# A change to a kernel

A Trainium2 kernel in raw Bass. Each change is traced through the code before it is run; then its result is given, and at the end why.

## The inputs

From the reference program:

~~~python
D_MODEL = 1024
BATCH = 1
SEQ = 1024
DEPTH = 2
RET_HEADS = 4
RET_DK = 128
RET_DV = 256
RET_CHUNK = 128
RET_THETA = 10000.0
DIL_HEADS = 8
DIL_HD = 64
DIL_PAIRS = ((128, 1), (512, 4), (2048, 16))
DIL_BLOCK = 128
ROPE_THETA = 500000.0
ROPE_DIMS = DIL_HD // 4
GDN_HEADS = 8
GDN_DK = 128
GDN_DV = 128
GDN_CHUNK = 64
GDN_CONV = 4
D_FF = 2816
FFN_CONV = 3
DN_ALPHA = (2.0 * DEPTH) ** 0.25
DN_BETA = (8.0 * DEPTH) ** -0.25
EPS = 1e-5
N_EVEN = (DEPTH + 1) // 2
N_ODD = DEPTH // 2
RET_QK_W = RET_HEADS * RET_DK
RET_V_W = RET_HEADS * RET_DV
DIL_W = DIL_HEADS * DIL_HD
EV_IN = 2 * RET_QK_W + 2 * RET_V_W + 3 * DIL_W
EV_MIX = RET_V_W + DIL_W
GDN_W = GDN_HEADS * GDN_DK
OD_IN = 4 * GDN_W + 2 * GDN_HEADS
kernel_name = "hybrid_retention_dilated_gdn_deepnorm"
F32 = jnp.float32
_drawn_inputs = setup_inputs
def setup_inputs(seed: int = 0) -> dict:
    key = jax.random.key(seed)
    ks = jax.random.split(key, 20)
    nrm = lambda kk, shape, scale: jax.random.normal(kk, shape, F32) * scale
    x = nrm(ks[0], (BATCH, SEQ, D_MODEL), 1.0)
    start = jax.random.randint(ks[1], (BATCH, 1), 0, 4096, dtype=jnp.int32)
    positions = start + jnp.arange(SEQ, dtype=jnp.int32)[None, :]
    ev_w_in = nrm(ks[2], (N_EVEN, D_MODEL, EV_IN), D_MODEL ** -0.5)
    ev_w_out = nrm(ks[3], (N_EVEN, EV_MIX, D_MODEL), EV_MIX ** -0.5 * DN_BETA)
    od_w_in = nrm(ks[4], (N_ODD, D_MODEL, OD_IN), D_MODEL ** -0.5)
    od_conv_w = nrm(ks[5], (N_ODD, GDN_CONV, 3 * GDN_W), GDN_CONV ** -0.5)
    od_a_log = jnp.log(jax.random.uniform(ks[6], (N_ODD, GDN_HEADS), F32, 1.0, 16.0))
    dt = jnp.exp(jax.random.uniform(ks[7], (N_ODD, GDN_HEADS), F32, math.log(1e-3), math.log(1e-1)))
    od_dt_bias = dt + jnp.log(-jnp.expm1(-dt))
    od_norm_w = 1.0 + nrm(ks[8], (N_ODD, GDN_DV), 0.02)
    od_w_out = nrm(ks[9], (N_ODD, GDN_W, D_MODEL), GDN_W ** -0.5 * DN_BETA)
    ffn_w_up = nrm(ks[10], (DEPTH, D_MODEL, 2 * D_FF), D_MODEL ** -0.5)
    ffn_conv_w = nrm(ks[11], (DEPTH, FFN_CONV, 2 * D_FF), FFN_CONV ** -0.5)
    ffn_conv_b = nrm(ks[12], (DEPTH, 2 * D_FF), 0.01)
    ffn_w_down = nrm(ks[13], (DEPTH, D_FF, D_MODEL), D_FF ** -0.5 * DN_BETA)
    ln1_g = 1.0 + nrm(ks[14], (DEPTH, D_MODEL), 0.02)
    ln1_b = nrm(ks[15], (DEPTH, D_MODEL), 0.01)
    ln2_g = 1.0 + nrm(ks[16], (DEPTH, D_MODEL), 0.02)
    ln2_b = nrm(ks[17], (DEPTH, D_MODEL), 0.01)
    return {"x": x, "positions": positions, "ev_w_in": ev_w_in, "ev_w_out": ev_w_out,
            "od_w_in": od_w_in, "od_conv_w": od_conv_w, "od_a_log": od_a_log,
            "od_dt_bias": od_dt_bias, "od_norm_w": od_norm_w, "od_w_out": od_w_out,
            "ffn_w_up": ffn_w_up, "ffn_conv_w": ffn_conv_w, "ffn_conv_b": ffn_conv_b,
            "ffn_w_down": ffn_w_down, "ln1_g": ln1_g, "ln1_b": ln1_b,
            "ln2_g": ln2_g, "ln2_b": ln2_b}
def setup_inputs(seed=0):
    import zlib
    import numpy as np
    out = dict(_drawn_inputs(seed))
    spreads = {}
    factors = {'od_norm_w': 24.525, 'ffn_conv_b': 8.0, 'ln1_b': 3.571, 'ln2_b': 3.768}
    for name, (base, spread) in spreads.items():
        noise = np.random.default_rng([zlib.crc32(name.encode()), seed]).standard_normal(out[name].shape)
        drawn = base * np.exp(spread * noise) if base else spread * noise
        out[name] = __import__('jax').numpy.asarray(drawn.astype(out[name].dtype))
    for name, factor in factors.items():
        out[name] = (out[name] * factor).astype(out[name].dtype)
    return out
~~~

## The kernel

This version passes the check below. Parts that the changes do not touch are left out, as marked.

~~~python
from contextlib import ExitStack
import numpy as np
import concourse.bass as bass
import concourse.mybir as mybir
from concourse.alu_op_type import AluOpType as ALU
P = 128
SEQ = 1024
D = 1024
TT = SEQ // P
KD = D // P
NB = 512
HALF_T = TT // 2
HALF = SEQ // 2
# ... lines 14 to 42 left out
    def sem(self, name):
        self.sems.append(self.nc.alloc_semaphore(name=f"{self.prefix}_{name}"))
        return self.sems[-1]
# ... lines 46 to 54 left out
class Beside:
    def __init__(self, **steps):
        self.steps = steps
    def run(self, name, eng):
        if name in self.steps:
            self.steps[name](eng)
class Ahead:
    def __init__(self, sc, name, place, cuts, sources, n_in):
        self.place, self.sources = place, sources
        self.w_in = [sc.sem(f"{name}_w_in{s}") for s in range(n_in)]
# ... lines 65 to 68 left out
    def load(self, sp):
        width = 2 * D // len(self.sources)
        for i, source in enumerate(self.sources):
            sp.dma_start(self.place[2][:, i * width:(i + 1) * width], source).then_inc(self.w_in[i], 16)
    def split_hi(self, act):
        hi, lo, raw = self.place
        for sem in self.w_in[:len(self.sources)]:
# ... lines 76 to 98 left out
class OpeningWeights:
    def __init__(self, top, name, place, w):
        self.hi, self.lo, self.raw = (part.rearrange("p (k n) -> p k n", n=HALF) for part in place)
        self.w = w
        self.w_in = [top.sem(f"{name}_w_open{s}") for s in range(2)]
        self.w_hi_done, self.w_lo_done = top.sem(f"{name}_w_hi_done"), top.sem(f"{name}_w_lo_done")
    def load(self, sp):
        for s in range(2):
            sp.dma_start(self.raw[:, 2 * s:2 * s + 2], self.w[:, 2 * s:2 * s + 2, 0:HALF]).then_inc(self.w_in[s], 16)
    def split_hi(self, act):
        for s in range(2):
            act.wait_ge(self.w_in[s], 16)
            act.copy(self.hi[:, 2 * s:2 * s + 2], self.raw[:, 2 * s:2 * s + 2]).then_inc(self.w_hi_done, 1)
    def split_lo(self, dve):
        for s in range(2):
            cut = slice(2 * s, 2 * s + 2)
            dve.wait_ge(self.w_hi_done, s + 1)
            dve.tensor_tensor(self.lo[:, cut], self.raw[:, cut], f32(self.hi[:, cut]), ALU.subtract).then_inc(self.w_lo_done, 1)
# ... lines 117 to 133 left out
class Late:
# ... lines 135 to 184 left out
    def wait_hi_copied(self, eng):
        eng.wait_ge(self.hi_copied, TT - self.FIRST)
    def wait_copied(self, eng):
        eng.wait_ge(self.raw_copied, TT - self.FIRST)
# ... lines 189 to 193 left out
    def wait_stored(self, eng):
        eng.wait_ge(self.stored, 32)
# ... lines 196 to 271 left out
def project_tokens(nc, name, xhi, xlo, w, n_tiles, out, x_dram=None, beside=None, func=ACT.Copy,
                   stored=None, first=None, places=None):
    with ExitStack() as ctx:
        sc = Scope(nc, ctx, name)
# ... lines 276 to 284 left out
        w_in = first.w_in if first else [sc.sem(f"w_in{s}") for s in range(2)]
# ... lines 286 to 292 left out
        KH = KD // 2
# ... lines 294 to 305 left out
        def _(sp):
            def load_w(n, s):
                sp.wait_ge(lo_ready, KD * n + KH * (s + 1))
                sp.dma_start(w_raw[:, s * KH:(s + 1) * KH, :],
                             w[ds(n, 1), :, s * KH:(s + 1) * KH, :].rearrange("a p k n -> p (a k) n")
                             ).then_inc(w_in[s], 16)
# ... lines 312 to 328 left out
        def _(act):
# ... lines 330 to 335 left out
            def split_hi(n, with_x=False, done=0):
                for k in range(done, KD):
                    if k % KH == 0:
                        act.wait_ge(w_in[k // KH], 16 * n + 16)
# ... lines 340 to 427 left out
def project_pairs(nc, name, xhi, xlo, w, n_tiles, out, x_dram, beside, stored, chunk, factor, cos, sin, ident):
    KH = KD // 2
# ... lines 430 to 432 left out
    with ExitStack() as ctx:
        sc = Scope(nc, ctx, name)
# ... lines 435 to 443 left out
        w_in = [sc.sem(f"w_in{b}") for b in range(4)]
# ... lines 445 to 477 left out
        def _(sp):
            def load_w(n, s, place, b):
                sp.dma_start(place, w[n, :, s * KH:(s + 1) * KH, :]).then_inc(w_in[b], 16)
# ... lines 481 to 584 left out
        def _(act):
# ... lines 586 to 593 left out
            def split_hi(g, i):
# ... lines 595 to 599 left out
                if i < 2:
                    act.wait_ge(w_in[i], 16 * (g + 2))
                elif i == 6:
                    act.wait_ge(w_in[3], 16 * (g + 1))
# ... lines 604 to 622 left out
            for k in range(KD):
                if k % KH == 0:
                    act.wait_ge(w_in[k // KH], 16)
# ... lines 626 to 641 left out
            for g in range(GROUPS):
                for i in range(ORDER):
                    if i < ORDER - 1:
                        split_hi(g, i + 1)
                    elif g + 1 < GROUPS:
# ... lines 647 to 654 left out
        def _(dve):
# ... lines 656 to 677 left out
            def first_sums(g):
                for b in range(2, 4):
                    dve.wait_ge(w_in[b], 16 * (g + 1))
# ... lines 681 to 689 left out
            def add(g, i):
                p = ORDER * g + i
                for t in range(HALF_T):
                    if i == 1:
                        kept, made, side = stage, ORDER * g + 1, 1
                        dve.wait_ge(copied, 4 * HALF_T * g + t + 1)
                    elif i == 4:
                        kept, made, side = stage, ORDER * g + 3, 3
                        dve.wait_ge(copied, 4 * HALF_T * g + 2 * HALF_T + t + 1)
                    else:
                        kept, made, side = u2, ORDER * g + 5, 5
                        dve.wait_ge(copied, 4 * HALF_T * g + HALF_T + t + 1)
                    dve.wait_ge(prod_done, HALF_T * made + t + 1)
                    dve.tensor_tensor(kept[:, t], kept[:, t], banks(g, side)[:, t], ALU.add).then_inc(added, 1)
# ... lines 704 to 720 left out
            for g in range(GROUPS):
                for i in range(ORDER):
                    if i < ORDER - 1:
                        split_lo(g, i + 1)
                    elif g + 1 < GROUPS:
# ... lines 726 to 748 left out
def ffn_up(nc, kept, xhi, xlo, x_raw, w_raw, w, taps_dram, h_dram, h_stored, first, places, following, rows, ident, late=None):
    KH = KD // 2
# ... lines 751 to 753 left out
    with ExitStack() as ctx:
        sc = Scope(nc, ctx, kept.prefix + "_tiles")
        c, conv, h = (x_raw[:, 2 * n:2 * n + 2] for n in range(3))
        sums = x_raw[:, 6:8].rearrange("p a (k n) -> p (a k) n", n=P).rearrange("p (i k) n -> p i k n", k=KH)
        taps = kept.sbuf("taps", [P, KF, 2, FFN_CONV + 1])
        kept.sbuf("align", [P, 16])
# ... lines 760 to 765 left out
        first_in, first_hi, first_lo = first.w_in[0], first.hi_ready, first.lo_ready
# ... lines 767 to 777 left out
        c11_done, c12_done, c21_done, c22_done = (kept.sem(f"c{e}_done") for e in (11, 12, 21, 22))
        tap_done = kept.sem("tap_done")
        tap_added = kept.sem("tap_added")
        gate_done = kept.sem("gate_done")
        up_done = kept.sem("up_done")
        h_done = kept.sem("h_done")
# ... lines 784 to 810 left out
        def last_tap(act, j, g):
            if j < PLAIN:
                act.wait_ge(evicted, 2 * j + g + 1)
            elif g == 0:
# ... lines 815 to 1165 left out
def project_out(nc, name, a, k_tiles, w, resid, gain, bias, ident, out, hi=None, place=None,
                first=None, following=None, rows=None, a_stored=None, lead=None, raw=None, spread=False, more=None):
    with ExitStack() as ctx:
        sc = Scope(nc, ctx, name)
# ... lines 1170 to 1196 left out
        w_in = first.w_in if first else [sc.sem(f"w_in{s}") for s in range(2)]
# ... lines 1198 to 1234 left out
        def raws(e):
# ... lines 1236 to 1242 left out
            return a_from, w_raw[:, e // 2], a_landed, w_in[e // 2], 16 * (2 * KP - ENDING // 2 + 1)
# ... lines 1244 to 1248 left out
        def wait_finished(eng, t):
            if beside(t):
                eng.wait_ge(finished[1], besides.index(t) + 1)
            else:
                eng.wait_ge(finished[0], in_turn(t))
# ... lines 1254 to 1257 left out
        def _(sp):
# ... lines 1259 to 1261 left out
            def load(step, k, s, hf):
                sp.wait_ge(lo_ready, 2 * step + 2)
                sp.dma_start(w_raw[:, s], w[ds(k, 1)].rearrange("a p n -> (a p) n")).then_inc(w_in[s], 16)
# ... lines 1265 to 1269 left out
            if rows:
                for s in range(2):
                    sp.wait_ge(lo_ready, 7 + s)
                    sp.wait_ge(a_stored[s], 16 * (KP - 1))
# ... lines 1274 to 1283 left out
            if rows:
                for s in range(2):
                    sp.wait_ge(a_stored[s], 16 * KP)
# ... lines 1287 to 1309 left out
        def _(act):
# ... lines 1311 to 1316 left out
            for hf in range(2):
                with act.Fori(1 if first and hf == 0 else 0, KP - hf * ENDING // 2) as i:
                    for s in range(2):
# ... lines 1320 to 1324 left out
                        act.wait_ge(w_in[s], 16 * (hf * KP + i) + 16)
# ... lines 1326 to 1430 left out
        def _(dve):
# ... lines 1432 to 1462 left out
                dve.tensor_scalar(rstd[:, t], mean_var[:, t, 1:2], EPS, None, ALU.add).then_inc(rstd_ready, 1)
            def centre(t):
                dve.wait_ge(moments, t + 1)
                dve.scalar_tensor_tensor(out=y[:, t], in0=y[:, t], scalar=mean_var[:, t, 0:1], in1=gain_b[:],
                                         op0=ALU.subtract, op1=ALU.mult).then_inc(centred, 1)
            def finish(t):
                dve.wait_ge(centred, in_turn(t))
                dve.wait_ge(rstd_done, t + 1)
                dve.scalar_tensor_tensor(out=y[:, t], in0=y[:, t], scalar=rstd[:, t], in1=bias_b[:],
                                         op0=ALU.mult, op1=ALU.add).then_inc(finished[0], 1)
            if lead:
                lead.run("vector", dve)
            if first and not rows:
                for s in range(2):
                    dve.wait_ge(hi_ready, s + 3)
                    dve.tensor_tensor(a_lo[:, s], a_part(s, s, 0), f32(a_hi[:, s]), ALU.subtract).then_inc(lo_ready, 1)
            with dve.Fori(1 if first else 0, KP) as i:
                for s in range(2):
                    split_lo(0, 2 * i + s, s)
            split_lo(1, 0, 0)
            dve.wait_ge(resid_in, 16 * TT)
            dve.wait_ge(affine_in, 32)
            for t in range(HALF_T):
                add_resid(t)
            for k in range(1, PEELED):
                split_lo(1, k, k % 2)
                if k <= 2:
                    tile_moments(2 * k - 2)
                    tile_moments(2 * k - 1)
                elif k <= 2 + HALF_T:
                    centre(k - 3)
                    finish(k - 3)
            if KP - ENDING // 2 > PEELED // 2:
                with dve.Fori(PEELED // 2, KP - ENDING // 2) as i:
                    for s in range(2):
                        split_lo(1, 2 * i + s, s)
            for e in range(ENDING):
                split_lo_ending(e)
            if following:
                following.split_lo(dve)
            if spread or more:
                for t in range(HALF_T, OWN):
                    add_resid(t)
                    tile_moments(t)
                    centre(t)
                    finish(t)
            else:
                add_resid(HALF_T)
                for t in range(HALF_T, TT):
                    if t + 1 < TT:
                        add_resid(t + 1)
                    tile_moments(t)
                for t in range(HALF_T, TT):
                    if not beside(t):
                        centre(t)
                        finish(t)
        @block.gpsimd
        def _(pool):
            pool.wait_ge(power_set, 1)
            for t in range(OWN):
                pool.wait_ge(rstd_ready, t + 1)
                pool.tensor_tensor(rstd[:, t], rstd[:, t], power[:], ALU.pow).then_inc(rstd_done, 1)
                if beside(t):
                    i = besides.index(t)
                    pool.wait_ge(rstd_done, t + 1)
                    pool.tensor_tensor(shift[:, i], mean_var[:, t, 0:1], rstd[:, t], ALU.mult).then_inc(shifted, 1)
                    pool.wait_ge(shifted, i + 1)
                    pool.tensor_scalar(shift[:, i], shift[:, i], -1.0, None, ALU.mult).then_inc(nmr_done, 1)
            pool.wait_ge(affine_in, 32)
            for i, t in enumerate(besides):
                pool.wait_ge(normed, i + 1)
                pool.tensor_tensor(y[:, t], y[:, t], gain_b[:], ALU.mult).then_inc(scaled, 1)
                pool.wait_ge(scaled, i + 1)
                pool.tensor_tensor(y[:, t], y[:, t], bias_b[:], ALU.add).then_inc(finished[1], 1)
        if more:
            return Late(y, gain_b, bias_b, stats, mean_var, rstd, power, ident, out, hi, raw, sums(TT - 1))
def project_blocks(nc, name, w, resid, gain, bias, out, one, first, rows, a_stored, lead, lent):
    KH = KF // 2
    BLOCKS = (KH + 1) // 2
# ... lines 1542 to 1547 stand in the diff
        a_kept = sc.sbuf("a_kept", [P, KH, HALF])
        w_kept = sc.sbuf("w_kept", [P, KH, HALF])
        a_raw = sc.sbuf("a_raw", [P, KH, HALF])
        hi_own, lo_own = (sc.sbuf(f"{part}_own", [P, 2 * D], F32R) for part in ("hi", "lo"))
        y = sc.sbuf("y", [P, TT, D])
        stats = sc.sbuf("stats", [P, TT, 2, 6])
        mean_var = sc.sbuf("mean_var", [P, TT, 2])
# ... lines 1555 to 1564 stand in the diff
        a_hi_done, a_lo_done, w_hi_done, w_lo_done = rows.a_hi_done, rows.a_lo_done, first.w_hi_done, first.w_lo_done
        a_sum, w_sum = sc.sem("a_sum"), sc.sem("w_sum")
        used = sc.sem("used")
        tile_done = sc.sem("tile_done")
        added = sc.sem("added")
        stats_done, moments = sc.sem("stats_done"), sc.sem("moments")
        rstd_ready, rstd_done = sc.sem("rstd_ready"), sc.sem("rstd_done")
        centred, finished = sc.sem("centred"), sc.sem("finished")
        stored = sc.sem("stored")
        dram = rows.dram
        LEFT, RIGHT = slice(0, NB), slice(NB, 2 * NB)
        FIRST_TOKS, LAST_TOKS = slice(0, HALF), slice(HALF, SEQ)
        def block(c):
            i, s = divmod(c, BLOCKS)
            return (s - 1) % BLOCKS if i == P3 else s
        def size(j):
            return min(2, KH - 2 * j)
# ... lines 1582 to 1588 stand in the diff
        def slot(c):
            s = c % 4
            if s < 2:
                cut = slice(2 * s, 2 * s + 2)
                return rows.hi[:, cut], rows.lo[:, cut], first.hi[:, cut], first.lo[:, cut]
            hi, lo = (part.rearrange("p (x k n) -> p x k n", x=2, n=HALF) for part in (one[:2] if s == 2 else (hi_own, lo_own)))
            return hi[:, 0], lo[:, 0], hi[:, 1], lo[:, 1]
        def a_source(c):
            i, j = c // BLOCKS, block(c)
            return kept(a_raw if i in (P4, P5, P2) else a_kept, j)
        def w_source(c):
            i, j = c // BLOCKS, block(c)
            return kept(w_kept, j) if i in (P1, P6) else ring(ring_of(c), j)
        def tile(n, t):
# ... lines 1603 to 1609 stand in the diff
            def load_a_kept(j):
                sp.dma_start(kept(a_kept, j), dram[:, 2 * j:2 * j + size(j), LAST_TOKS]).then_inc(a_kept_in[j], 16)
            def load_w_kept(j):
                sp.dma_start(kept(w_kept, j), w[:, 2 * j:2 * j + size(j), LEFT]).then_inc(w_kept_in[j], 16)
            def load_a(use, j):
                if use == 1:
                    sp.wait_ge(a_sum, j + 1)
                if use > 1:
                    sp.wait_ge(a_lo_done, BLOCKS * (P4 if use == 2 else P5) + j + 1)
                k = 2 * j + (0, KH, 0, KH)[use]
# ... lines 1620 to 1631 stand in the diff
                    n, s = divmod(q - 2 * BLOCKS, BLOCKS)
# ... lines 1633 to 1639 stand in the diff
                load_a_kept(j)
                load_w_kept(j)
            for j in range(2):
                load_a_kept(j)
                load_a(0, j)
            lead.run("sync", sp)
            for j in range(2):
                load_ring(2 * j)
                load_ring(2 * j + 1)
                load_w_kept(j)
            for j in range(2, BLOCKS):
# ... lines 1651 to 1675 stand in the diff
                sp.dma_start(out[t * P:(t + 1) * P, :], y[:, t]).then_inc(stored, 16)
            sp.wait_ge(stored, 16 * TT)
        @code.scalar
        def _(act):
            def split_a(c):
                i, j = c // BLOCKS, block(c)
                if c >= 4:
                    act.wait_ge(used, c - 3)
                if i == P1:
                    act.wait_ge(a_kept_in[j], 16)
                elif i in (P4, P2):
                    act.wait_ge(a_in[j], 32 if i == P4 else 64)
                else:
                    act.wait_ge(a_sum, BLOCKS * (P7, P6, P5, P3).index(i) + j + 1)
                act.copy(slot(c)[0][:, 0:size(j)], a_source(c)).then_inc(a_hi_done, 1)
            def split_w(c):
                i, j = c // BLOCKS, block(c)
                if i == P1:
                    act.wait_ge(w_kept_in[j], 16)
                elif i in (P7, P6):
                    act.wait_ge(w_sum, 2 * j + (1 if i == P7 else 2))
                elif i in (P4, P5):
                    act.wait_ge(w_sum, 2 * BLOCKS + BLOCKS * (P4, P5).index(i) + j + 1)
                else:
                    wait_ring(act, ring_of(c))
                act.copy(slot(c)[2][:, 0:size(j)], w_source(c)).then_inc(w_hi_done, 1)
            lead.run("scalar", act)
            for c in range(2, CHUNKS):
                split_a(c)
                split_w(c)
        @code.tensor
        def _(pe):
            def bank(i, t):
                return acc[:, 0 if i in (P1, P6, P5, P3) else 1, t]
            def ready(c):
                pe.wait_ge(a_lo_done, c + 1)
                pe.wait_ge(w_lo_done, c + 1)
            def room(i, t):
                if i >= 2:
                    pe.wait_ge(added, HALF_T * (i - 2) + t + 1)
            def step(c, k, t):
                i, s = divmod(c, BLOCKS)
                ah, al, wh, wl = (part[:, k] for part in slot(c))
                opens = i in (P1, P7, P2)
                tok = slice(t * P, (t + 1) * P)
                begins = opens and s == 0 and k == 0
                ends = s == BLOCKS - 1 and k == size(block(c)) - 1
                pe.matmul(bank(i, t), ah[:, tok], wh, start=begins, stop=False, skip_group_check=not opens)
                pe.matmul(bank(i, t), ah[:, tok], wl, start=False, stop=False, skip_group_check=not opens)
                return pe.matmul(bank(i, t), al[:, tok], wh, start=False, stop=ends, skip_group_check=not opens)
            for c in range(CHUNKS - ENDING):
                ready(c)
                for k in range(size(block(c))):
                    for t in range(HALF_T):
                        if c % BLOCKS == 0 and k == 0:
                            room(c // BLOCKS, t)
                        mm = step(c, k, t)
                mm.then_inc(used, 1)
            for t in range(HALF_T):
                for c in range(CHUNKS - ENDING, CHUNKS):
                    if t == 0:
                        ready(c)
                    for k in range(size(block(c))):
                        mm = step(c, k, t)
                mm.then_inc(tile_done, 1)
        @code.vector
        def _(dve):
            dve.memset(power[:], -0.5).then_inc(power_set, 1)
            def sum_a(i, j):
                n = (P7, P6, P5, P2).index(i)
                if i == P7:
                    dve.wait_ge(a_kept_in[j], 16)
                if n > 0:
                    dve.wait_ge(a_sum, BLOCKS * (n - 1) + j + 1)
                dve.wait_ge(a_in[j], 16 * (n + 1))
                of, held = kept(a_kept, j), kept(a_raw, j)
                if i == P7:
                    if j > 1:
                        dve.wait_ge(a_lo_done, BLOCKS * P1 + j + 1)
                    dve.tensor_tensor(of, of, held, ALU.subtract).then_inc(a_sum, 1)
                elif i == P6:
                    dve.wait_ge(a_lo_done, BLOCKS * P7 + j + 1)
                    dve.tensor_tensor(of, held, of, ALU.subtract).then_inc(a_sum, 1)
                elif i == P5:
# ... lines 1760 to 1765 stand in the diff
                dve.tensor_tensor(al, a_source(c), f32(ah), ALU.subtract).then_inc(a_lo_done, 1)
                dve.wait_ge(w_hi_done, c + 1)
                dve.tensor_tensor(wl, w_source(c), f32(wh), ALU.subtract).then_inc(w_lo_done, 1)
            def add(n, t):
                if n == P3:
                    dve.wait_ge(tile_done, t + 1)
                else:
                    dve.wait_ge(used, BLOCKS * (n + 1))
                if n == P1:
                    dve.wait_ge(left_in, 16 * HALF_T)
                if n == P7:
                    dve.wait_ge(whole_in, 16 * HALF_T)
                if n == P3:
                    dve.wait_ge(right_in, 16 * HALF_T)
                total = acc[:, 0 if n in (P1, P6, P5, P3) else 1, t]
                if n in (P4, P5, P2):
                    dve.wait_ge(added, HALF_T * {P4: P6, P5: P7, P2: P1}[n] + t + 1)
                    dve.tensor_tensor(tile(n, t), tile(n, t), total, ALU.add).then_inc(added, 1)
                else:
                    dve.scalar_tensor_tensor(out=tile(n, t), in0=tile(n, t), scalar=DN_ALPHA, in1=total,
                                             op0=ALU.mult, op1=ALU.add).then_inc(added, 1)
            def half_stats(t, b):
                dve.bn_stats(stats[:, t, b], y[:, t, b * NB:(b + 1) * NB]).then_inc(stats_done, 1)
            def tile_moments(t, count):
                dve.wait_ge(stats_done, count)
                dve.bn_aggr(mean_var[:, t], stats[:, t].rearrange("p b c -> p (b c)")).then_inc(moments, 1)
                dve.wait_ge(moments, t + 1)
                dve.tensor_scalar(rstd[:, t], mean_var[:, t, 1:2], EPS, None, ALU.add).then_inc(rstd_ready, 1)
            def centre(t):
                dve.wait_ge(moments, t + 1)
                dve.scalar_tensor_tensor(out=y[:, t], in0=y[:, t], scalar=mean_var[:, t, 0:1], in1=gain_b,
                                         op0=ALU.subtract, op1=ALU.mult).then_inc(centred, 1)
            def finish(t):
                dve.wait_ge(centred, t + 1)
                dve.wait_ge(rstd_done, t + 1)
                dve.scalar_tensor_tensor(out=y[:, t], in0=y[:, t], scalar=rstd[:, t], in1=bias_b,
                                         op0=ALU.mult, op1=ALU.add).then_inc(finished, 1)
            lead.run("vector", dve)
            for c in range(2, CHUNKS):
                i, s = divmod(c, BLOCKS)
# ... lines 1806 to 1811 stand in the diff
                if i > P1 and s in (3, 4):
                    for t in (2 * s - 6, 2 * s - 5):
                        add(i - 1, t)
                if c in (BLOCKS * P3 - 1, BLOCKS * P3):
                    early = 0 if c < BLOCKS * P3 else 2
                    for t in (early, early + 1):
                        dve.wait_ge(added, HALF_T * P5 + t + 1)
                        for b in range(2):
                            half_stats(t, b)
                        tile_moments(t, 2 * t + 2)
                if c in (BLOCKS * P3 + 1, BLOCKS * P3 + 2):
                    if c == BLOCKS * P3 + 1:
                        dve.wait_ge(affine_in, 32)
                    centre(c - BLOCKS * P3 - 1)
                    finish(c - BLOCKS * P3 - 1)
            for t in range(2, HALF_T):
                centre(t)
                finish(t)
            for t in range(HALF_T):
                dve.wait_ge(added, HALF_T * P2 + t + 1)
                half_stats(HALF_T + t, 0)
            for t in range(HALF_T, TT):
                add(P3, t - HALF_T)
                dve.wait_ge(added, HALF_T * (P3 - 1) + t + 1)
                half_stats(t, 1)
                tile_moments(t, 2 * HALF_T + t + 1)
                centre(t)
# ... lines 1839 to 1859 stand in the diff
                pool.tensor_tensor(rstd[:, t], rstd[:, t], power[:], ALU.pow).then_inc(rstd_done, 1)
def project_heads(nc, name, a, w, resid, gain, bias, ident, out, hi, raw, place, first, following, held, a_held):
    ENDING = 4
    STEPS = 2 * KD - ENDING
    EARLY, OWN = Late.FIRST, TT - 1
    PLACE = (0, 0, 0, 1, 0, 1)
    with ExitStack() as ctx:
        sc = Scope(nc, ctx, name)
        w_raw = sc.sbuf("w_raw", [P, 2, D])
        w_hi, w_lo = (part.rearrange("p (s n) -> p s n", s=2) for part in place[:2])
        w_held_hi, w_held_lo = held
        a_held_hi, a_held_lo = a_held
        a_hi = sc.sbuf("a_hi", [P, 2, HALF], F32R)
        a_lo = sc.sbuf("a_lo", [P, 2, HALF], F32R)
        y = sc.sbuf("y", [P, TT, D])
        gain_b = sc.sbuf("gain_b", [P, D])
        bias_b = sc.sbuf("bias_b", [P, D])
        stats = sc.sbuf("stats", [P, TT, 2, 6])
        mean_var = sc.sbuf("mean_var", [P, TT, 2])
        rstd = sc.sbuf("rstd", [P, TT, 1])
        power = sc.sbuf("power", [P, 1])
        acc = sc.psum("acc", [P, HALF_T, 2, NB])
        w_in = [sc.sem(f"w_in{s}") for s in range(2)]
        resid_in = sc.sem("resid_in")
        affine_in = sc.sem("affine_in")
        power_set = sc.sem("power_set")
        a_hi_done, a_lo_done = sc.sem("a_hi_done"), sc.sem("a_lo_done")
        w_hi_done, w_lo_done = sc.sem("w_hi_done"), sc.sem("w_lo_done")
        held_hi_done, held_lo_done = sc.sem("held_hi_done"), sc.sem("held_lo_done")
        step_done = sc.sem("step_done")
        tile_done = sc.sem("tile_done")
        summed = sc.sem("summed")
        stats_done = sc.sem("stats_done")
        moments = sc.sem("moments")
        rstd_ready, rstd_done = sc.sem("rstd_ready"), sc.sem("rstd_done")
        centred, finished = sc.sem("centred"), sc.sem("finished")
        turned, raw_copied = sc.sem("turned"), sc.sem("raw_copied")
        stored = sc.sem("stored")
        loads = [2, 3, 4, 5, 6, 7, 0, 1, 2, 3]
        def sums(t):
            return acc[:, t % HALF_T].rearrange("p b n -> p (b n)")
        def turned_ps(t):
            return sums(PLACE[t]).rearrange("p (k t) -> p k t", t=P)
        def half(step):
            return slice(0, HALF) if step < KD else slice(HALF, SEQ)
        def weights(step):
            k = step % KD
            if k >= ENDING:
                return w_held_hi[:, k - ENDING], w_held_lo[:, k - ENDING]
            return w_hi[:, k % 2], w_lo[:, k % 2]
        block = ctx.enter_context(nc.Block())
        @block.sync
        def _(sp):
            def load_w(i):
                if i >= 2:
                    sp.wait_ge(w_lo_done, i - 1)
                sp.dma_start(w_raw[:, i % 2], w[loads[i]]).then_inc(w_in[i % 2], 16)
            load_w(0)
            load_w(1)
            for t in range(2):
                sp.dma_start(y[:, t], resid[t * P:(t + 1) * P, :]).then_inc(resid_in, 16)
            for i in range(2, 5):
                load_w(i)
                for t in (2 * i - 2, 2 * i - 1):
                    sp.dma_start(y[:, t], resid[t * P:(t + 1) * P, :]).then_inc(resid_in, 16)
            sp.dma_start(gain_b[:], gain.broadcast_to([P, D])).then_inc(affine_in, 16)
            sp.dma_start(bias_b[:], bias.broadcast_to([P, D])).then_inc(affine_in, 16)
            following.load(sp)
            for i in range(5, len(loads)):
                load_w(i)
            for t in range(OWN - 1):
                sp.wait_ge(finished, t + 1)
                sp.dma_start(out[t * P:(t + 1) * P, :], y[:, t]).then_inc(stored, 16)
            sp.wait_ge(stored, 16 * (OWN - 1))
        @block.scalar
        def _(act):
            def split_a(step):
                if step == KD + 1:
                    act.wait_ge(tile_done, HALF_T)
                elif step >= 2:
                    act.wait_ge(step_done, step - 1 if step < KD + 1 else step - 2)
                act.copy(a_hi[:, step % 2], a[:, step % KD, half(step)]).then_inc(a_hi_done, 1)
            def split_w(step):
                i = step - 2
                act.wait_ge(w_in[i % 2], 16 * (i // 2 + 1))
# ... lines 1945 to 1961 left out
        def _(pe):
            keep_busy(pe, acc[:, HALF_T - 1, 1, 0:P], ident, 8)
            def operands_ready(step):
# ... lines 1965 to 1967 left out
                else:
                    pe.wait_ge(w_lo_done, step - 1)
# ... lines 1970 to 2021 left out
        def _(dve):
# ... lines 2023 to 2027 left out
            def split_w(step):
                i = step - 2
                dve.wait_ge(w_hi_done, i + 1)
                dve.tensor_tensor(weights(step)[1], w_raw[:, i % 2], f32(weights(step)[0]), ALU.subtract).then_inc(w_lo_done, 1)
# ... lines 2032 to 2151 left out
def by_pairs(eng, body):
    with eng.Fori(0, TT // 2 - 1) as i:
# ... lines 2154 to 2157 left out
def by_chunks(eng, body):
    body(0, 0, False, True, True)
    body(1, 1, True, True, True)
    with eng.Fori(1, TT // 2 - 1) as i:
# ... lines 2162 to 2172 left out
        sc = Scope(nc, ctx, "ret")
# ... lines 2174 to 2451 left out
        sc = Scope(nc, ctx, "dil")
# ... lines 2453 to 2733 left out
def conv_tokens(nc, name, xhi, xlo, x_raw, w_raw, w, taps_dram, ident, n_tiles, feat, out, sumsq, first, places, following, stored, late):
    QK, Q = 2 * GDN_HEADS, GDN_HEADS
    KH = KD // 2
# ... lines 2737 to 2743 left out
    with ExitStack() as ctx:
        sc = Scope(nc, ctx, name)
# ... lines 2746 to 2929 left out
        def _(act):
# ... lines 2931 to 2959 left out
            def last_tap(j, g):
# ... lines 2961 to 2963 left out
                elif g == 0:
# ... lines 2965 to 3189 left out
def project_gate(nc, name, xhi, xlo, differences, w, out, beside, stored, first, places, over, kv_stored, chunk, feat, kv, gc_rows,
                 delta_consts, ident):
    KH = KD // 2
    ORDER = 7
    with ExitStack() as ctx:
        sc = Scope(nc, ctx, name)
        b11, b21 = (sc.sbuf(f"raw{n}", [P, KH, NB]) for n in (11, 21))
        kept = sc.sbuf("kept", [P, HALF_T, NB])
# ... lines 3198 to 3202 left out
        w_in = {n: sc.sem(f"w_in{n}") for n in (11, 21, 12, 22)}
# ... lines 3204 to 3209 left out
        other = beside(Scope(nc, ctx, f"{name}_beside"), [acc[:, 1, 2], acc[:, 1, 3], kept[:, 0]])
# ... lines 3211 to 3213 left out
        def source(p):
            return (None, b21, kept, b12, b11, b22, b21)[p]
# ... lines 3216 to 3227 left out
        def _(sp):
            other.run("loads", sp)
            for n, place, tile, c in ((21, b21, 0, 1), (12, b12, 1, 0), (11, b11, 0, 0), (22, b22, 1, 1)):
                sp.dma_start(place[:], w[tile, :, chunks[c], :]).then_inc(w_in[n], 16)
            for i, (h, n, place) in enumerate(((0, 0, stage), (1, 1, stage), (0, 1, kept), (1, 0, stage))):
# ... lines 3233 to 3282 left out
        def _(act):
            def split_hi(p):
                if p >= 2:
                    act.wait_ge(prod_done, HALF_T * (p - 1))
                if p in (1, 5):
                    act.wait_ge(w_in[21 if p == 1 else 22], 16)
# ... lines 3289 to 3292 left out
            def keep(p, tiles):
# ... lines 3294 to 3298 left out
                for t in tiles:
                    act.wait_ge(prod_done, HALF_T * p + t + 1)
                    act.copy((kept if p == 2 else stage)[:, t], banks(p)[:, t]).then_inc(copied, 1)
            def silu(i):
                place = kept if i == 2 else stage
# ... lines 3304 to 3332 left out
        def _(dve):
# ... lines 3334 to 3337 left out
            def add(i):
                place, p, n_copied, made = ((stage, 1, 1, 1), (stage, 3, 3, 3), (kept, 5, 2, 5))[i]
# ... lines 3340 to 3348 left out
            for n in (11, 12, 22):
                dve.wait_ge(w_in[n], 16)
            dve.tensor_tensor(b12[:], b11[:], b12[:], ALU.subtract).then_inc(w_summed, 1)
            dve.wait_ge(w_summed, 1)
            dve.tensor_tensor(kept[:], b22[:], b12[:], ALU.subtract).then_inc(w_summed, 1)
# ... lines 3354 to 3356 left out
            dve.tensor_tensor(b11[:], kept[:], b11[:], ALU.add).then_inc(w_summed, 1)
            dve.wait_ge(lo_ready, KH)
            dve.wait_ge(hi_ready, KH)
            dve.tensor_tensor(b21[:], b21[:], kept[:], ALU.subtract).then_inc(w_summed, 1)
# ... lines 3361 to 3370 left out
def project_decay(sc, lent, xhi, xlo, w_dram, a_log, dt_bias, upper, ident, gates, sumsq, gc_rows):
# ... lines 3372 to 3381 left out
    shared = lent[2][0:4 * H]
# ... lines 3383 to 3385 left out
    both = lent[0][:, 0:TT * 4 * H].rearrange("p (t h) -> p t h", t=TT)
    acc = sc.sbuf("acc", [P, TT, 2 * H])
    sums, whole = (lent[1][:, i * TT * H:(i + 1) * TT * H] for i in range(2))
    turned_sums = lent[1][0:TT * H, 2 * TT * H:2 * TT * H + P]
# ... lines 3390 to 3407 left out
    def project(pe):
        pe.wait_ge(split, 2)
        def part(hf, ks, opening, last):
            tok = slice(hf * HALF, (hf + 1) * HALF)
            for k in ks:
                pe.matmul(lent[hf][0:4 * H], w_both[:, k], xhi[:, k, tok], start=(opening and k == ks[0]), stop=False,
                          skip_group_check=not opening)
                mm = pe.matmul(lent[hf][0:2 * H], w_hi[:, k], xlo[:, k, tok], start=False, stop=(last and k == ks[-1]),
# ... lines 3416 to 3463 left out
    def gate_steps(dve):
# ... lines 3465 to 3471 left out
        dve.tensor_copy(shared, lent[0][0:4 * H]).then_inc(shared_copied, 1)
        dve.wait_ge(shared_copied, 1)
        dve.wait_ge(rows_done, 1)
        dve.tensor_tensor(rows[:, HALF:SEQ], lent[1][0:4 * H], shared, ALU.add).then_inc(rows_copied, 1)
        dve.wait_ge(rows_done, 2)
        dve.tensor_copy(rows[:, 0:HALF], lent[0][0:4 * H]).then_inc(rows_copied, 1)
# ... lines 3478 to 3532 left out
def delta_rule(nc, feat, kv, gc_rows, gate_dram, norm_w, upper, ident, gates, gate_stored, kv_stored, a, following, chunk):
# ... lines 3534 to 3539 left out
    with ExitStack() as ctx:
        sc = Scope(nc, ctx, "gdn")
# ... lines 3542 to 3650 left out
        def _(pe):
# ... lines 3652 to 3745 left out
            def turn_out(n):
# ... lines 3747 to 3749 left out
                elif n + 2 == TT:
# ... lines 3751 to 4073 left out
def build(nc, t, out):
# ... lines 4075 to 4087 left out
        sc = Scope(nc, ctx, name)
# ... lines 4089 to 4098 left out
        sc = Scope(nc, ctx, name)
# ... lines 4100 to 4107 left out
        sc = Scope(nc, ctx, name)
# ... lines 4109 to 4117 left out
        sc = Scope(nc, ctx, name)
# ... lines 4119 to 4123 left out
        sc = Scope(nc, ctx, name)
# ... lines 4125 to 4130 left out
    with ExitStack() as top_ctx:
# ... lines 4132 to 4178 left out
        with ExitStack() as x2_ctx:
# ... lines 4180 to 4183 left out
            late = project_out(nc, "ffn0_down", None, KF, k_rows(t["ffn_down0"]), x1, t["ln2_g"][0:1], t["ln2_b"][0:1],
                               ident, x2, x2_hi, place=two, first=down_first, following=qkv_first,
                               rows=rows, a_stored=h_stored[0], lead=rest, raw=mixed[:, 0:KD], more=more)
# ... lines 4187 to 4190 left out
            project_gate(nc, "odd_gate", x2_hi, x2_lo, differences, t["od_w_gate"], gate,
                         lambda sc, lent: project_decay(sc, lent, x2_hi, x2_lo, t["od_w_ba"], t["od_a_log"],
# ... lines 4193 to 4270 left out
~~~

## The check

Each version is built for the chip and then run in the instruction-level simulator with its race detector on. The run must end, and the outputs must be finite and agree with the reference within bounds. A version can fail by a data race, a semaphore race, a deadlock, NaN or inf, wrong values, a read of memory that it has not written, or a refusal by the build. The simulator fills memory that was never written with NaN and refuses most reads of bytes that still belong to an earlier tile.

## Change 1, to the kernel above

~~~diff
--- before.py
+++ after.py
@@ -1542,6 +1542,7 @@
     ORDER = 7
     CHUNKS = ORDER * BLOCKS
     ENDING = 3
+    RING = 6
     P1, P7, P6, P4, P5, P2, P3 = range(ORDER)
     with ExitStack() as ctx:
         sc = Scope(nc, ctx, name)
@@ -1555,10 +1556,10 @@
         rstd = sc.sbuf("rstd", [P, TT, 1])
         power = sc.sbuf("power", [P, 1])
         acc = sc.psum("acc", [P, 2, HALF_T, NB])
-        w_ring = lent[:, 0:4].rearrange("p e (k n) -> p e k n", n=HALF)
+        w_ring = lent[:, 0:RING].rearrange("p e (k n) -> p e k n", n=HALF)
         gain_b, bias_b = lent[:, 6], lent[:, 7]
         a_kept_in, w_kept_in, a_in = ([sc.sem(f"{part}_in{j}") for j in range(BLOCKS)] for part in ("a_kept", "w_kept", "a"))
-        w_in = [sc.sem(f"w_in{e}") for e in range(4)]
+        w_in = [sc.sem(f"w_in{e}") for e in range(RING)]
         left_in, whole_in, right_in = sc.sem("left_in"), sc.sem("whole_in"), sc.sem("right_in")
         affine_in = sc.sem("affine_in")
         power_set = sc.sem("power_set")
@@ -1582,7 +1583,7 @@
         def kept(x, j):
             return x[:, 2 * j:2 * j + size(j)]
         def ring(q, j):
-            return w_ring[:, q % 4, 0:size(j)]
+            return w_ring[:, q % RING, 0:size(j)]
         def ring_of(c):
             i, s = divmod(c, BLOCKS)
             return 2 * s + 1 if i == P7 else BLOCKS * (2 + (P4, P5, P2, P3).index(i)) + s
@@ -1603,7 +1604,7 @@
             half, cols = ((1, LEFT), (0, RIGHT), (0, LEFT), (0, LEFT), (0, RIGHT), (1, LEFT), (1, RIGHT))[n]
             return y[:, HALF_T * half + t, cols]
         def wait_ring(eng, q):
-            eng.wait_ge(w_in[q % 4], 16 * (q // 4 + 1))
+            eng.wait_ge(w_in[q % RING], 16 * (q // RING + 1))
         code = ctx.enter_context(nc.Block())
         @code.sync
         def _(sp):
@@ -1620,12 +1621,12 @@
                 toks = (FIRST_TOKS, FIRST_TOKS, LAST_TOKS, LAST_TOKS)[use]
                 sp.dma_start(kept(a_raw, j), dram[:, k:k + size(j), toks]).then_inc(a_in[j], 16)
             def load_ring(q):
-                if 4 <= q < 4 + 2 * BLOCKS:
-                    sp.wait_ge(w_sum, q - 3)
+                if RING <= q < RING + 2 * BLOCKS:
+                    sp.wait_ge(w_sum, q - RING + 1)
                     if q % 2:
-                        sp.wait_ge(w_lo_done, BLOCKS * P7 + (q - 4) // 2 + 1)
-                elif q >= 4:
-                    sp.wait_ge(w_lo_done, BLOCKS * P4 + q - 4 - 2 * BLOCKS + 1)
+                        sp.wait_ge(w_lo_done, BLOCKS * P7 + (q - RING) // 2 + 1)
+                elif q >= RING:
+                    sp.wait_ge(w_lo_done, BLOCKS * P4 + q - RING - 2 * BLOCKS + 1)
                 if q < 2 * BLOCKS:
                     j, down, cols = q // 2, (KH, 0)[q % 2], RIGHT
                 else:
@@ -1633,7 +1634,7 @@
                     j = block(BLOCKS * (P4, P5, P2, P3)[n] + s)
                     down, cols = KH, (LEFT, RIGHT, LEFT, RIGHT)[n]
                 k = 2 * j + down
-                sp.dma_start(ring(q, j), w[:, k:k + size(j), cols]).then_inc(w_in[q % 4], 16)
+                sp.dma_start(ring(q, j), w[:, k:k + size(j), cols]).then_inc(w_in[q % RING], 16)
             for s in range(2):
                 sp.wait_ge(a_stored[s], 16 * (BLOCKS))
             for j in range(2, BLOCKS):
@@ -1651,25 +1652,24 @@
                 load_a(0, j)
             for t in range(HALF_T, TT):
                 sp.dma_start(y[:, t, LEFT], resid[t * P:(t + 1) * P, LEFT]).then_inc(left_in, 16)
+            for s in range(2):
+                sp.wait_ge(a_stored[s], 16 * KH)
             for q in range(4, 2 * BLOCKS):
                 load_ring(q)
             for t in range(HALF_T):
                 sp.dma_start(y[:, t], resid[t * P:(t + 1) * P, :]).then_inc(whole_in, 16)
-            for s in range(2):
-                sp.wait_ge(a_stored[s], 16 * KH)
             for j in range(BLOCKS):
                 load_a(1, j)
-            for q in range(2 * BLOCKS, 2 * BLOCKS + 4):
-                load_ring(q)
+                load_ring(2 * BLOCKS + j)
             sp.dma_start(gain_b, gain.broadcast_to([P, D])).then_inc(affine_in, 16)
             sp.dma_start(bias_b, bias.broadcast_to([P, D])).then_inc(affine_in, 16)
             for t in range(HALF_T, TT):
                 sp.dma_start(y[:, t, RIGHT], resid[t * P:(t + 1) * P, RIGHT]).then_inc(right_in, 16)
             for use in (2, 3):
                 for j in range(BLOCKS):
-                    load_ring(2 * BLOCKS + 4 + BLOCKS * (use - 2) + j)
+                    load_ring(BLOCKS * (use + 1) + j)
                     load_a(use, j)
-            for q in range(4 * BLOCKS + 4, 6 * BLOCKS):
+            for q in range(5 * BLOCKS, 6 * BLOCKS):
                 load_ring(q)
             for t in range(TT):
                 sp.wait_ge(finished, t + 1)
@@ -1760,6 +1760,19 @@
                     dve.tensor_tensor(held, of, held, ALU.add).then_inc(a_sum, 1)
                 else:
                     dve.tensor_tensor(of, held, of, ALU.subtract).then_inc(a_sum, 1)
+            def first_sums_w(j):
+                wait_ring(dve, 2 * j)
+                wait_ring(dve, 2 * j + 1)
+                dve.tensor_tensor(ring(2 * j + 1, j), ring(2 * j, j), ring(2 * j + 1, j), ALU.subtract).then_inc(w_sum, 1)
+                dve.wait_ge(w_sum, 2 * j + 1)
+                dve.wait_ge(w_kept_in[j], 16)
+                dve.wait_ge(w_lo_done, BLOCKS * P1 + j + 1)
+                dve.tensor_tensor(kept(w_kept, j), kept(w_kept, j), ring(2 * j + 1, j), ALU.add).then_inc(w_sum, 1)
+            def sum_w(i, j):
+                q = BLOCKS * (2 if i == P4 else 3) + j
+                wait_ring(dve, q)
+                dve.wait_ge(w_sum, 2 * j + 2)
+                dve.tensor_tensor(ring(q, j), ring(q, j), kept(w_kept, j), ALU.subtract).then_inc(w_sum, 1)
             def split_lo(c):
                 ah, al, wh, wl = (part[:, 0:size(block(c))] for part in slot(c))
                 dve.wait_ge(a_hi_done, c + 1)
@@ -1806,6 +1819,10 @@
                 after, j = divmod(c + 2, BLOCKS)
                 if after in (P7, P6, P5):
                     sum_a(after, j)
+                if after == P7:
+                    first_sums_w(j)
+                if after in (P4, P5):
+                    sum_w(after, j)
                 split_lo(c)
                 if i == P2:
                     sum_a(P2, s)
@@ -1839,21 +1856,6 @@
                 finish(t)
         @code.gpsimd
         def _(pool):
-            def sum_w(q, j):
-                wait_ring(pool, q)
-                pool.wait_ge(w_sum, 2 * j + 2)
-                pool.tensor_tensor(ring(q, j), ring(q, j), kept(w_kept, j), ALU.subtract).then_inc(w_sum, 1)
-            for j in range(BLOCKS):
-                wait_ring(pool, 2 * j)
-                wait_ring(pool, 2 * j + 1)
-                pool.tensor_tensor(ring(2 * j + 1, j), ring(2 * j, j), ring(2 * j + 1, j), ALU.subtract).then_inc(w_sum, 1)
-                pool.wait_ge(w_sum, 2 * j + 1)
-                pool.wait_ge(w_kept_in[j], 16)
-                pool.wait_ge(w_lo_done, BLOCKS * P1 + j + 1)
-                pool.tensor_tensor(kept(w_kept, j), kept(w_kept, j), ring(2 * j + 1, j), ALU.add).then_inc(w_sum, 1)
-            for n in range(2):
-                for j in range(BLOCKS):
-                    sum_w(BLOCKS * (2 + n) + j, j)
             pool.wait_ge(power_set, 1)
             for t in range(TT):
                 pool.wait_ge(rstd_ready, t + 1)
~~~

### Trace

1. The diff in order.
- `RING = 6`: a new constant.
- `w_ring` covers `lent[:, 0:6]`, not `0:4`. `w_in` grows to six semaphores.
- `ring`, `wait_ring` and the increment in `load_ring` take `% RING`.
- `load_ring` waits on `w_sum` and `w_lo_done` with bounds rewritten around `RING`.
- On sync, the `a_stored[s], 16 * KH` waits move above ring loads 4 to 11. Ring loads 12 to 17 interleave with `load_a(1, j)`, and the later loops are renumbered.
- `first_sums_w` and `sum_w` are new on the vector queue, writing `ring` and `w_kept` and incrementing `w_sum`.
- The vector loop calls them before `split_lo(c)`.
- The gpsimd copies are removed.

2. Constants. D_FF is 2816, so KF = 22, KH = 11 and BLOCKS = 6. CHUNKS = 42, and P1, P7, P6, P4, P5, P2, P3 are 0 to 6. Ring numbers 0 to 11 feed P7 and the sums, 12 to 17 feed P4, 18 to 23 P5, 24 to 29 P2 and 30 to 35 P3. Block 5 has size 1, the others 2.

3. Does the wider ring touch other tiles? Each `e` holds 2 x 512 fp32. The ring takes indices 0 to 5, while `gain_b, bias_b = lent[:, 6], lent[:, 7]`, so these do not meet. Indices 4 and 5 had no user in this function. Which tile `lent` is, is not printed at the call. If it is the `x_raw` of `ffn_up`, then `h` lies at `x_raw[:, 4:6]` and is read by the h stores. Loads 4 and 5 now have no `w_sum` wait, but they come after `sp.wait_ge(a_stored[s], 16 * KH)` on the same queue. Ring loads 0 to 3 keep their old places and their old guard. A full count of a DMA's increments means its data has landed, as the DMA page of the Trainium skill states, so the stores have then read `h`. Other holders of those indices would stand in unprinted lines.

4. Reuse of a slot, q from 6 to 17. The earlier tenant is q - 6, and the wait is `w_sum >= q - 5`. Increments of `w_sum` are 2j + 1 for the subtraction and 2j + 2 for the add.
- q = 6: tenant 0 (j = 0) is read only by the subtraction; the wait is 1. Right.
- q = 7: tenant 1 is read by the add (`w_sum` 2) and by P7 chunk 6; waits are 2 and `w_lo_done >= 6 + 0 + 1 = 7`. Right, since `split_lo(6)` is increment 7 and follows the scalar copy through `w_hi_done`.
- q = 12: tenant 6, wait 7, which is the subtraction of j = 3.
- q = 17: tenant 11, waits 12 and `w_lo_done >= 6 + 5 + 1 = 12`, which is chunk 11.
Parity is kept because RING is even, so the `q % 2` test still picks the tenants that are split.

5. Reuse for q from 18. The wait is `w_lo_done >= 18 + q - 6 - 12 + 1 = q + 1`. The tenant q - 6 belongs to chunk 18 + (q - 18) = q, whose low split is increment q + 1. For q = 18, 24 and 35 this gives 19, 25 and 36, matching chunks 18, 24 and 35. P3 permutes blocks, but `ring_of` numbers by s, and the load takes its block from `block(...)`, so both sides agree.

6. Is `w_sum` still ordered? The vector loop has `after = c + 2` in units of six: `first_sums_w(j)` at c = 4 + j, `sum_w(P4, j)` at c = 16 + j, `sum_w(P5, j)` at c = 22 + j. That yields counts 1 to 12, 13 to 18 and 19 to 24. The scalar waits of `split_w` expect 2j + 1, 2j + 2, 12 + j + 1 and 18 + j + 1. They agree, and one engine makes all increments.

7. Can the vector queue wait for a load that waits for the vector queue? `first_sums_w(j)` sits ahead of `split_lo(c)`, so this is tight.
- j = 0, c = 4: rings 0 and 1, loaded early.
- j = 2, c = 6: rings 4 and 5 need only `a_stored`. The call of `lead.run` precedes the loop on vector, scalar and sync alike. No printed line of the loop before c = 6 feeds an h store; the stores themselves are in lines left out.
- j = 3, c = 7: ring 7 needs `w_lo_done >= 7`, and chunks 0 to 6 have been split by then. Exactly enough.
- j = 4, c = 8: ring 9 needs 6 + 1 + 1 = 8; chunks 0 to 7 give 8.
- j = 5, c = 9: ring 11 needs 6 + 2 + 1 = 9; chunks 0 to 8 give 9.
There is no cycle, although there is no spare count.

8. The preceding chunks must be able to move. Chunk 6 on scalar waits `w_sum >= 1` (c = 4), `a_sum >= 1` (c = 4) and `used >= 3`, which the tensor queue reaches from chunk 2. Chunk 8 needs `w_sum >= 5` from c = 6 and `used >= 5`. `room` for P6 at chunk 12 needs `added` from c = 9 and 10, and `left_in` loads precede the moved waits. These clear.

9. The interleaved loads. `sum_a(P6, j)` at c = 10 + j needs `load_a(1, j)`, which now stands behind ring 12 + j - 1.
- c = 10: `load_a(1, 0)` follows ring 11, needing 9 splits; 10 are done.
- c = 12: `load_a(1, 2)` follows ring 13, needing `w_lo_done >= 10`; 12 are done.
- c = 15: `load_a(1, 5)` follows ring 16, needing `w_sum >= 11`, made at c = 9.
`whole_in` loads precede these, and `add(P7)` first wants them at c = 15. The source half for use 1 is still behind the KH wait.

10. Later loads. `BLOCKS * (use + 1) + j` gives 18 to 23 and 24 to 29; the tail gives 30 to 35, so no number is missed or repeated. At c = 22 + j, `sum_w(P5, j)` needs ring 18 + j, which waits for 19 + j splits; 22 + j are done. `load_a(2, j)` waits `a_lo_done >= 19 + j`, also done. P2 chunk 30 + j needs ring 24 + j, which waits for 25 + j; P3 chunk 36 + j needs 31 + j. All clear.

11. Same-engine hazards. The vector page of the Trainium skill warns that the drain does not make a read-after-write safe. `first_sums_w` waits `w_sum >= 2j + 1` between its two instructions, and `sum_w` waits 2j + 2. The in-place write of `w_kept` waits `w_lo_done >= j + 1`, after both P1 reads of it. Scalar may read ring 2j + 1 while the add reads it; both are reads.

12. Semaphore `w_in[q % 6]`: load q is issued only after a count that a consumer raised having waited for load q - 6, so two loads never share one in flight, and `q // 6 + 1` counts turns correctly (q = 35 gives 96). Operands are fp32 in SBUF, starting at one partition, legal for VectorE. The removed gpsimd waits all reappear on vector; the `power_set` and `rstd_ready` loop is untouched.

13. No fault follows from the printed lines. The riskiest new access is the load of rings 4 and 5 into `lent[:, 4:6]`, closed by `sp.wait_ge(a_stored[s], 16 * KH)` above it; next is the exact count at c = 7 to 9, closed by `split_lo(c - 1)` having run. The remaining doubt is what unprinted code keeps in those two indices. The forecast is a pass.

Verdict before the run: it passes the check (chance of passing: 85 in 100).

### Result

The version passed the check. It also gave the right result on a Trainium2 chip.

## Why change 1 passed

A near version deadlocked:

~~~text
DeadlockException: Deadlock detected!
simulate(): machine quiescent with 15 timeline(s) still parked — deadlock:
  Core 0: DVE waits for SP, SP waits for DVE.
  The program has branches, so an instruction said to be still to come may never run.
  Core 0: DVE is stuck at I-28850 (TensorTensor, kernel.py:1766): ffn1_down_w_in1 (Sem187) is 16
~~~

From that version to this one (the hunks that bear on the fault; 2 others are left out):

~~~diff
--- before.py
+++ after.py
@@ -1543,4 +1543,5 @@
     CHUNKS = ORDER * BLOCKS
     ENDING = 3
+    RING = 6
     P1, P7, P6, P4, P5, P2, P3 = range(ORDER)
     with ExitStack() as ctx:
@@ -1556,8 +1557,8 @@
         power = sc.sbuf("power", [P, 1])
         acc = sc.psum("acc", [P, 2, HALF_T, NB])
-        w_ring = lent[:, 0:4].rearrange("p e (k n) -> p e k n", n=HALF)
+        w_ring = lent[:, 0:RING].rearrange("p e (k n) -> p e k n", n=HALF)
         gain_b, bias_b = lent[:, 6], lent[:, 7]
         a_kept_in, w_kept_in, a_in = ([sc.sem(f"{part}_in{j}") for j in range(BLOCKS)] for part in ("a_kept", "w_kept", "a"))
-        w_in = [sc.sem(f"w_in{e}") for e in range(4)]
+        w_in = [sc.sem(f"w_in{e}") for e in range(RING)]
         left_in, whole_in, right_in = sc.sem("left_in"), sc.sem("whole_in"), sc.sem("right_in")
         affine_in = sc.sem("affine_in")
@@ -1583,5 +1584,5 @@
             return x[:, 2 * j:2 * j + size(j)]
         def ring(q, j):
-            return w_ring[:, q % 4, 0:size(j)]
+            return w_ring[:, q % RING, 0:size(j)]
         def ring_of(c):
             i, s = divmod(c, BLOCKS)
@@ -1604,5 +1605,5 @@
             return y[:, HALF_T * half + t, cols]
         def wait_ring(eng, q):
-            eng.wait_ge(w_in[q % 4], 16 * (q // 4 + 1))
+            eng.wait_ge(w_in[q % RING], 16 * (q // RING + 1))
         code = ctx.enter_context(nc.Block())
         @code.sync
@@ -1621,10 +1622,10 @@
                 sp.dma_start(kept(a_raw, j), dram[:, k:k + size(j), toks]).then_inc(a_in[j], 16)
             def load_ring(q):
-                if 4 <= q < 4 + 2 * BLOCKS:
-                    sp.wait_ge(w_sum, q - 3)
+                if RING <= q < RING + 2 * BLOCKS:
+                    sp.wait_ge(w_sum, q - RING + 1)
                     if q % 2:
-                        sp.wait_ge(w_lo_done, BLOCKS * P7 + (q - 4) // 2 + 1)
-                elif q >= 4:
-                    sp.wait_ge(w_lo_done, BLOCKS * P4 + q - 4 - 2 * BLOCKS + 1)
+                        sp.wait_ge(w_lo_done, BLOCKS * P7 + (q - RING) // 2 + 1)
+                elif q >= RING:
+                    sp.wait_ge(w_lo_done, BLOCKS * P4 + q - RING - 2 * BLOCKS + 1)
                 if q < 2 * BLOCKS:
                     j, down, cols = q // 2, (KH, 0)[q % 2], RIGHT
@@ -1634,5 +1635,5 @@
                     down, cols = KH, (LEFT, RIGHT, LEFT, RIGHT)[n]
                 k = 2 * j + down
-                sp.dma_start(ring(q, j), w[:, k:k + size(j), cols]).then_inc(w_in[q % 4], 16)
+                sp.dma_start(ring(q, j), w[:, k:k + size(j), cols]).then_inc(w_in[q % RING], 16)
             for s in range(2):
                 sp.wait_ge(a_stored[s], 16 * (BLOCKS))
@@ -1652,14 +1653,13 @@
             for t in range(HALF_T, TT):
                 sp.dma_start(y[:, t, LEFT], resid[t * P:(t + 1) * P, LEFT]).then_inc(left_in, 16)
+            for s in range(2):
+                sp.wait_ge(a_stored[s], 16 * KH)
             for q in range(4, 2 * BLOCKS):
                 load_ring(q)
             for t in range(HALF_T):
                 sp.dma_start(y[:, t], resid[t * P:(t + 1) * P, :]).then_inc(whole_in, 16)
-            for s in range(2):
-                sp.wait_ge(a_stored[s], 16 * KH)
             for j in range(BLOCKS):
                 load_a(1, j)
-            for q in range(2 * BLOCKS, 2 * BLOCKS + 4):
-                load_ring(q)
+                load_ring(2 * BLOCKS + j)
             sp.dma_start(gain_b, gain.broadcast_to([P, D])).then_inc(affine_in, 16)
             sp.dma_start(bias_b, bias.broadcast_to([P, D])).then_inc(affine_in, 16)
~~~

The tightest place is `first_sums_w(j)`, which the vector loop runs before `split_lo(c)` at c = 4 + j. It waits for ring 2j + 1, whose load may itself wait for a vector split.

With six slots, rings 4 and 5 reuse nothing, so at c = 6 both loads wait only for `a_stored`. Ring 7 replaces ring 1, the P7 operand of chunk 6, and needs `w_lo_done` at 6 + (7 - 6)//2 + 1 = 7. At c = 7 chunks 0 to 6 have been split, so the count is met exactly. Rings 9 and 11 need 8 and 9, met the same way at c = 8 and 9.

The near version has four slots. Ring 5 replaces ring 1 and waits `BLOCKS * P7 + (q - 4) // 2 + 1` = 7, which is `split_lo(6)`. That call stands behind `first_sums_w(2)`, which waits for ring 5: `w_in[1]` at 32. The message fits: `ffn1_down_w_in1` is 16, so of the loads that raise it only ring 1 has landed, with DVE waiting for SP and SP for DVE.

The rule comes from the code: each queue issues in order, so a wait ahead of `split_lo(c)` must not need that split. The two extra slots are safe from the h stores if `lent` holds `h`, through the moved `a_stored[s], 16 * KH` wait; the call that names `lent` is not printed.

The trace in hindsight. The forecast was right. Step 7 decided it: it took j = 2 to 5 in turn and found the counts 7, 8 and 9 met with none to spare at c = 7 to 9. The four-slot version stops one trip earlier, at j = 2 and c = 6, where ring 5 already needs 7 splits and only 6 have been made.

Steps 4, 5, 9 and 10 recount correctly.

Step 3 rested on left-out lines for the identity of `lent`, and said so; step 7 likewise for the h stores and `lead.run`. The pass, and the right result on the chip, settle that no other holder of indices 4 and 5 harmed these runs, and that nothing ahead of the moved `a_stored` waits closes a cycle.

To carry over. When sums that refill a ring move onto the queue that also frees its slots, compare, for each trip, the count that the needed load waits for with the increments that queue has made before that point; the number of slots decides whether it is met.
